# A change to a kernel

A Trainium2 kernel in raw Bass. Each change is traced through the code before it is run; then its result is given, and at the end why.

## The inputs

From the reference program:

~~~python
D_MODEL = 1024
BATCH = 1
SEQ = 512
DEPTH = 2
GRID_W = 64
Q_BLOCK = 128
RET_CHUNK = 128
NORM_EPS = 1e-6
DIFF_HEADS = 4
DIFF_HEAD_DIM = 64
DIFF_V_DIM = 2 * DIFF_HEAD_DIM
DIFF_WIDTH = DIFF_HEADS * DIFF_V_DIM
PARTIAL_ROT_DIM = DIFF_HEAD_DIM // 4
PARTIAL_ROPE_THETA = 500000.0
RET_HEADS = 4
RET_KEY_DIM = 128
RET_VAL_DIM = 128
RET_WIDTH = RET_HEADS * RET_VAL_DIM
RET_ROPE_THETA = 10000.0
GQA_Q_HEADS = 8
GQA_KV_HEADS = 2
GQA_GROUP = GQA_Q_HEADS // GQA_KV_HEADS
GQA_HEAD_DIM = 64
GQA_WIDTH = GQA_Q_HEADS * GQA_HEAD_DIM
AXIAL_DIM = GQA_HEAD_DIM // 2
AXIAL_ROPE_THETA = 10000.0
N_BRANCHES = 3
BRANCH_WIDTH = 512
D_FF = 4 * D_MODEL
IN_COLS = 7424
CTX_LEN = 256
D_MIX = D_MODEL
F_GROUPS = 4
F_GROUP_DIM = 64
F_WIDTH = F_GROUPS * F_GROUP_DIM
MLA_HEADS = 8
QK_NOPE_DIM = 64
QK_ROPE_DIM = 32
V_HEAD_DIM = 64
MLA_WIDTH = MLA_HEADS * V_HEAD_DIM
Q_LORA_RANK = 256
KV_LORA_RANK = 128
CONV_WIDTH = D_MIX - F_WIDTH - MLA_WIDTH
CONV_KERNEL = 31
N_MOD = 6
EPS = 1e-6
def setup_inputs(seed=0):
    out = dict(first_inputs(seed))
    for name, value in second_inputs(seed + 1).items():
        if name != "x":
            out[name + "_2"] = value
    return out
def setup_inputs(seed=0):
    import zlib
    import numpy as np
    out = dict(_drawn_inputs(seed))
    spreads = {}
    factors = {'diff_q_norm': 5.298,
     'diff_k_norm': 5.998,
     'diff_subln': 5.267,
     'ret_group_norm': 7.385,
     'gqa_q_norm': 8.0,
     'gqa_k_norm': 8.0,
     'ctx_2': 8.0,
     'c_ctx_2': 3.646,
     'b_mod_2': 5.203,
     'norm1_g_2': 8.0,
     'q_norm_g_2': 8.0,
     'w_uq_2': 3.764,
     'kv_norm_g_2': 8.0,
     'b_dw_2': 33.455,
     'conv_ln_g_2': 8.0,
     'conv_ln_b_2': 39.998,
     'norm2_g_2': 3.433}
    for name, (base, spread) in spreads.items():
        noise = np.random.default_rng([zlib.crc32(name.encode()), seed]).standard_normal(out[name].shape)
        drawn = base * np.exp(spread * noise) if base else spread * noise
        out[name] = __import__('jax').numpy.asarray(drawn.astype(out[name].dtype))
    for name, factor in factors.items():
        out[name] = (out[name] * factor).astype(out[name].dtype)
    return out
~~~

## The kernel

This version passes the check below. Parts that the changes do not touch are left out, as marked.

~~~python
import math
from contextlib import ExitStack
import numpy as np
import concourse.bass as bass
from concourse import mybir
F32 = mybir.dt.float32
F32R = mybir.dt.float32r
ACT = mybir.ActivationFunctionType
ALU = mybir.AluOpType
AX = mybir.AxisListType
P = 128
SEQ = 512
CTX = 256
ALL = SEQ + CTX
D = 1024
KT = D // P
DEPTH = 2
GRID_W = 64
NORM_EPS = 1e-6
HEAD_EPS = 1e-5
DIFF_HEADS, RET_HEADS, GQA_KV = 4, 4, 2
DIFF_Q, DIFF_K, DIFF_V = 0, 512, 1024
RET_Q, RET_K, RET_V, RET_G = 1536, 2048, 2560, 3072
GQA_Q, GQA_K, GQA_V = 3584, 4096, 4224
GATES = 4352
BRANCHES = 3
QUARTERS = 4
RAW = 4
PARTS = 4
TOEPLITZ = SEQ + SEQ - P
ROW = {}
# ... lines 32 to 39 left out
PARAM_ROWS = _at
MOD_COLS = 6 * KT
class Seq:
    def __init__(self):
        self.n = 0
    def __call__(self, count=1):
        self.n += count
        return self.n - count
class Step:
    def __init__(self, name, width=0, aux=None, branch=None, chunk=None, column=None, columns=None, d=None, dst=None,
                 gain=None, gate_reuse=None, h=None, hd=None, head=None, index=None, jt=None, kind=None, last=None,
                 layer=None, maps=None, n=None, norm=None, pair=None, part=None, qt=None, root=None, rope=None,
                 scale=None, score=None, slot=None, sq=None, t=None, table=None, tap=None, tile=None, tiles=None,
                 use=None, v=None, what=None):
        self.name, self.width = name, width
        self.aux, self.branch, self.chunk, self.column, self.columns, self.d = aux, branch, chunk, column, columns, d
        self.dst, self.gain, self.gate_reuse, self.h, self.hd, self.head = dst, gain, gate_reuse, h, hd, head
        self.index, self.jt, self.kind, self.last, self.layer, self.maps = index, jt, kind, last, layer, maps
        self.n, self.norm, self.pair, self.part, self.qt, self.root = n, norm, pair, part, qt, root
        self.rope, self.scale, self.score, self.slot, self.sq, self.t = rope, scale, score, slot, sq, t
        self.table, self.tap, self.tile, self.tiles, self.use, self.v = table, tap, tile, tiles, use, v
        self.what = what
def interleave(a, b):
    out, i, j = [], 0, 0
    while i < len(a) or j < len(b):
        if j >= len(b) or (i < len(a) and i * len(b) <= j * len(a)):
            out.append(a[i])
            i += 1
        else:
            out.append(b[j])
            j += 1
    return out
def flat(steps):
    return [s for item in steps for s in (item if isinstance(item, list) else [item])]
def head_schedule(layer, num):
    heads = [("gqa", 0), ("ret", 0), ("gqa", 1), ("diff", 0), ("diff", 1), ("ret", 1), ("diff", 2), ("ret", 2),
             ("diff", 3), ("ret", 3)]
    projected, attended, finished = [], [], []
    for kind, h in heads:
        hd = num["head"]()
        made, att, fin = [], [], []
        def project(use, columns, **more):
            made.append(Step("project", use=use, columns=columns, kind=kind, hd=hd, layer=layer, **more))
        def rope(dst, slot, table, gain=None):
            r = Step("rope", dst=dst, slot=slot, table=table, gain=gain, hd=hd)
            return r
        if kind == "diff":
            q = rope("q", 0, 0, ROW["diff_q_norm"] + layer)
            k = rope("k", 0, 0, ROW["diff_k_norm"] + layer)
            project("normed", DIFF_Q + P * h, rope=q)
            project("normed", DIFF_K + P * h, rope=k)
            made.append(Step("head_norm", rope=q))
            project("value", DIFF_V + P * h)
            made += [Step("rotate", rope=q), Step("head_norm", rope=k), Step("rotate", rope=k),
                     Step("value_turn", hd=hd)]
            units = [Step("score", maps=2, qt=t, hd=hd, kind=kind, h=h, layer=layer) for t in range(4)]
        elif kind == "ret":
            q, k = rope("q", 0, 1), rope("k", 0, 1)
            project("plain", RET_Q + P * h, rope=q, scale=1.0)
            project("plain", RET_K + P * h, rope=k, scale=P ** -0.5)
            made.append(Step("rotate", rope=q))
            project("value", RET_V + P * h)
            made.append(Step("rotate", rope=k))
            project("swish", RET_G + P * h)
            made.append(Step("value_turn", hd=hd))
            units = []
        else:
            q0, q1 = (rope("q", s, 2, ROW["gqa_q_norm"] + layer) for s in range(2))
            k = rope("k", 0, 2, ROW["gqa_k_norm"] + layer)
            project("normed", GQA_Q + 2 * P * h, rope=q0)
            project("normed", GQA_K + 64 * h, rope=k)
            made.append(Step("head_norm", rope=q0))
            project("value", GQA_V + 64 * h)
            made += [Step("rotate", rope=q0), Step("head_norm", rope=k)]
            project("normed", GQA_Q + 2 * P * h + P, rope=q1)
            made += [Step("rotate", rope=k), Step("value_turn", hd=hd), Step("head_norm", rope=q1),
                     Step("rotate", rope=q1)]
            units = [Step("score", maps=1, qt=t, hd=hd, kind=kind, h=h, part=j, layer=layer)
                     for j in range(4) for t in range(4)]
        if kind == "ret":
            att.append(Step("decay", h=h, layer=layer, hd=hd))
            att += [Step("ret_score", jt=t, hd=hd) for t in range(4)]
            att.append(Step("attend", hd=hd, kind=kind, h=h, layer=layer))
            fin = [Step("ret_mean", head=att[-1])]
        else:
            ahead = 1 if kind == "diff" else 2
            for unit in units[:ahead]:
                att.append([unit, Step("softmax", score=unit)])
            for n, unit in enumerate(units):
                done = [Step("weights", score=unit)]
                if n + ahead < len(units):
                    att.append(units[n + ahead])
                    done.append(Step("softmax", score=units[n + ahead]))
                att.append(done)
                if unit.qt == 3:
                    att.append(Step("attend", hd=hd, kind=kind, h=h, layer=layer,
                                    part=unit.part if kind == "gqa" else 0))
        if kind != "gqa":
            fin.append(Step("final", head=att[-1]))
        projected.append(made)
        attended.append(att)
        finished.append(fin)
    order = []
    n = len(heads)
    for i in range(n + 2):
        a = (finished[i - 2] if i >= 2 else []) + (attended[i - 1] if 1 <= i <= n else [])
        made = projected[i] if i < n else []
        if 1 <= i <= n:
            columns = range(MOD_COLS * (i - 1) // n, MOD_COLS * i // n)
            made = interleave(made, [Step("mod", layer=layer, column=c) for c in columns])
        parts = [[Step("part", index=i, head=s) for i in range(PARTS - 1)] if s.name == "project" else [] for s in made]
        order += flat(interleave(a, [step for s, before in zip(made, parts) for step in before + [s]]))
    return order
def number_steps(order, num, last):
    for s in order:
        if s.name == "part" and s.index == 0:
            s.head.chunk, s.head.tile = num["chunk"](), num["tile"]()
        elif s.name == "project":
            if s.use in ("normed", "plain"):
                s.rope.n, s.rope.tile, s.rope.normed = num["rope"](), s.tile, s.use == "normed"
            if s.use == "normed":
                s.rope.sq = num["sq"]()
            if s.use == "value":
                s.earlier_turn, last["value_tile"] = last["value_turn"], s.tile
            if s.use == "swish":
                s.swish, s.earlier_tile = num["swish"](), last["swish_tile"]
                last["swish_tile"] = s.tile
        elif s.name == "mod":
            s.chunk, s.tile = num["chunk"](), num["tile"]()
        elif s.name == "head_norm":
            s.rope.sum_aux, s.rope.root, s.rope.norm = num["aux"](), num["root"](), num["normed"]()
        elif s.name == "rotate":
            s.rope.rot_aux, s.rope.rot = num["aux"](), num["rot"]()
            s.rope.free_after = last.get(("attend", s.rope.hd - 2), -1)
            last["ropes", s.rope.hd] = s.rope.rot + 1
        elif s.name == "value_turn":
            s.turn, s.tile = num["turn"](), last["value_tile"]
            last["value_turn"] = s.turn
            s.free_after = last.get(("attend", s.hd - 2), -1)
        elif s.name == "decay":
            s.n, s.turns, s.atts = num["decay"](), num["turn"].n, num["attend"].n
        elif s.name == "score":
            if num["unit"].n % 2 and s.maps == 2:
                num["unit"]()
            s.unit, s.max = num["unit"](s.maps), num["max"](s.maps)
            s.ropes_done = last["ropes", s.hd]
        elif s.name == "softmax":
            sc = s.score
            s.earlier_turn = max([last.get(("turned", (sc.unit + m) % 4), -1) for m in range(sc.maps)])
        elif s.name == "ret_score":
            s.unit, s.att, s.decay = num["unit"](), num["attend"].n, num["decay"].n - 1
            s.ropes_done = last["ropes", s.hd]
            if s.jt == 0:
                s.decay = last["decay", s.hd]
        elif s.name == "weights":
            s.w, s.turn, s.att = num["w"](), num["turn"](), num["attend"].n
            for m in range(s.score.maps):
                last["turned", (s.score.unit + m) % 4] = s.turn
        elif s.name == "attend":
            s.att = num["attend"]()
            s.last_turn, s.last_unit = num["turn"].n - 1, num["unit"].n - 1
            last["attend", s.hd] = s.att
            if s.kind != "gqa":
                s.earlier_split = last["final"]
            if s.kind == "diff":
                s.final_sq = num["final_sq"]()
            elif s.kind == "gqa":
                s.gqa = num["gqa"]()
        elif s.name == "ret_mean":
            s.aux, s.mean = num["aux"](), num["mean"]()
            s.head.final_sq = num["final_sq"]()
        elif s.name == "final":
            s.aux, s.root, s.v = num["aux"](), num["root"](), num["split"]()
            last["final"] = s.v
        if s.name == "decay":
            last["decay", s.hd] = s.n
    return order
def gate_schedule(num):
    order, used = [], {}
    for pair in range(KT // 2):
        for n in range(BRANCHES):
            branch = Step("branch", n=n, pair=pair, chunk=num["chunk"](), aux=num["aux"](2))
            order.append(branch)
            for t in range(2):
                s = Step("gate", n=n, pair=pair, t=t, d=2 * pair + t, chunk=num["chunk"](), tile=num["tile"](),
                         branch=branch, gate_reuse=used.get(t))
                used[t] = branch.aux + t
                if n == BRANCHES - 1:
                    s.v = num["split"]()
                order.append(s)
    return order
MLA_HEADS = 8
PROBS = 3
QK = 96
IN_FOURIER, IN_Q, IN_KV, IN_KR, IN_CONV, IN_GATE = 0, 256, 512, 576, 672, 928
TAPS = 31
PAD = TAPS // 2
CONV_IN = 2 * PAD + SEQ + 2 * PAD + CTX
CONV_OUT = SEQ + 2 * PAD + CTX
def mixer_schedule(last):
    width = SEQ if last else ALL
    begin = []
    for use, column, slot in (("conv", IN_CONV, 0), ("conv_gate", IN_GATE, 0), ("conv", IN_CONV + P, 1),
                              ("conv_gate", IN_GATE + P, 1), ("fourier", IN_FOURIER, 0),
                              ("fourier", IN_FOURIER + P, 1), ("kv", IN_KV, 0), ("kr", IN_KR, 0), ("q", IN_Q, 0),
                              ("q", IN_Q + P, 1)):
        begin.append(Step("in", use=use, column=column, slot=slot, width=ALL if use in ("kv", "kr") else width))
    main = [Step("key_rotate"), Step("rank_norm", what="kv", tiles=1, width=ALL)]
    main += [Step("fourier_features", index=i) for i in range(2 if last else 3)]
    main.append(Step("rank_norm", what="q", tiles=2, width=width))
    main += [Step("fourier_positions", index=t, width=width) for t in range(2)] \
        + [Step("fourier_map", index=t, width=width) for t in range(2)]
    main += [Step("values", index=i) for i in range(3)]
    def head(h):
        return [Step("head_query", h=h, width=width), Step("head_key", h=h), Step("head_rotate", h=h, width=width)]
    main += head(0)
    late = []
    per_head = 4 if last else 6
    units = [Step("mla_score", h=h, qt=t) for h in range(MLA_HEADS) for t in range(per_head)]
    for unit in units[:2]:
        main.append([unit, Step("mla_softmax", score=unit)])
    attend = None
    for h in range(MLA_HEADS):
        early, rest = [], []
        for t in range(per_head):
            n = per_head * h + t
            steps = early if t < per_head - 2 else rest
            done = [Step("mla_weights", score=units[n])]
            ahead = []
            if n + 2 < len(units):
                ahead.append(units[n + 2])
                done.append(Step("mla_softmax", score=units[n + 2]))
            if attend:
                ahead.append(attend)
                attend = None
            steps += [ahead, done]
        attend = Step("mla_attend", h=h, width=width)
        steps = interleave(early, head(h + 1) if h + 1 < MLA_HEADS else []) + rest
        (main if h < MLA_HEADS - 2 else late).extend(steps)
    late.append(attend)
    taps = [Step("tap", tap=t) for t in range(TAPS)]
    finish = [Step("conv_mean", width=width), Step("conv_norm", width=width)] \
        + [Step("conv_map", t=t, width=width) for t in range(2)]
    return flat(begin + interleave(main, taps) + interleave(late, finish))
def number_mixer(order, num, mark):
    for s in order:
        if s.name == "in":
            s.chunk, s.tile = num["chunk"](), num["tile"]()
            if s.use == "conv_gate":
                s.conv = num["conv_in"]()
            mark[s.use, s.slot] = s.tile
        elif s.name in ("key_rotate", "head_query", "head_key", "head_rotate", "values", "fourier_features",
                        "fourier_positions", "fourier_map", "mla_score", "conv_map"):
            s.tile, s.ring = num["tile"](), num["ring"]()
            if s.name in ("fourier_map", "conv_map"):
                s.y = num["y"]()
            if s.name == "key_rotate":
                s.source = mark["kr", 0]
                s.key_rope = num["key_rope"]()
            if s.name == "head_query":
                s.ropes = num["mla_rope"].n
                mark["query"] = s.tile
            if s.name == "head_key":
                s.free_after = mark.get(("mla_attend", s.h - 2), -1)
                mark["key", s.h] = s.tile
            if s.name == "head_rotate":
                s.source, s.rope = mark["query"], num["mla_rope"]()
                s.free_after = mark.get(("mla_attend", s.h - 2), -1)
                mark["mla_rope", s.h] = s.rope
            if s.name == "mla_score":
                s.max = num["mla_unit"]()
                s.rope, s.key_tile = mark["mla_rope", s.h], mark["key", s.h]
            if s.name.startswith("fourier") or s.name == "values":
                mark[s.name, s.index] = s.tile
        elif s.name == "mla_softmax":
            s.earlier_turn = mark.get(("mla_turned", s.score.max % PROBS), -1)
        elif s.name == "rank_norm":
            s.sq, s.mid, s.root = num["sq"](s.tiles), num["mid"](), num["root"]()
            s.source = [mark[s.what, t] for t in range(s.tiles)]
            s.normed = num["rank_normed"](s.tiles)
            mark["normed", s.what] = s.normed + s.tiles
        elif s.name == "tap":
            s.conv = num["conv_in"].n
        elif s.name == "mla_weights":
            s.w, s.mid, s.att, s.made = num["mla_w"](), num["mid"](), num["mla_att"].n, num["mid_made"]()
            mark["mla_turned", s.score.max % PROBS] = s.mid
        elif s.name == "mla_attend":
            s.att, s.mid, s.y = num["mla_att"](), num["mid"].n, num["y"]()
            mark["mla_attend", s.h] = s.att
        elif s.name == "conv_mean":
            s.mid, s.conv, s.made = num["mid"](), num["conv_done"](), num["mid_made"]()
        elif s.name == "conv_norm":
            s.mid, s.root, s.conv, s.made = num["mid"](), num["root"](), num["conv_normed"](), num["mid_made"]()
    return order
class Plan:
    def __init__(self):
        num = self.num = {k: Seq() for k in (
            "max head chunk tile rope sq value swish aux root normed rot turn decay unit pair w attend final_sq "
            "conv_in mid_made conv_done conv_normed ring y key_rope mla_rope mla_unit mla_w mla_att mid rank_normed "
            "gqa mean split final gate norm norm_tile mlp_tile residual x_turn").split()}
        last = {"value_turn": -1, "swish_tile": -1, "final": -1}
        self.layers = []
        for layer in range(DEPTH):
            s = Step("layer", layer=layer)
            s.norm1 = self.norm(KT)
            s.heads = number_steps(head_schedule(layer, num), num, last)
            s.heads_split_end = num["split"].n
            s.gates = gate_schedule(num)
            s.gates_split_end, s.attends, s.gates_aux_end = num["split"].n, num["attend"].n, num["aux"].n
            s.out = self.linear(KT)
            s.norm2 = self.norm(KT)
            s.mlp = self.linear(2 * KT * QUARTERS)
            s.mlp.tile_m = num["mlp_tile"](KT * QUARTERS)
            self.layers.append(s)
        self.context_tile = num["tile"](2)
        self.param_mid = num["mid"]()
        num["mid_made"]()
        self.first_chunks, self.first_tiles = num["chunk"].n, self.context_tile
        mark, self.second = {}, []
        for layer in range(DEPTH):
            last_one = layer == DEPTH - 1
            s = Step("layer", layer=layer, last=last_one, width=SEQ if last_one else ALL)
            s.norm1 = self.norm(KT, "mid", ALL)
            s.mixer = number_mixer(mixer_schedule(last_one), num, mark)
            s.marks = dict(mark)
            s.mixed_tiles, s.mixed_atts = num["tile"].n, num["mla_att"].n
            s.out = self.linear(KT)
            s.norm2 = self.norm(KT, "mid", s.width)
            s.mlp = self.linear(2 * KT * QUARTERS)
            s.mlp.tile_m = num["mlp_tile"](KT * QUARTERS)
            self.second.append(s)
        self.final = self.norm(KT, "mid", SEQ)
        for parts, after in ((self.layers, None), (self.second, self.final)):
            for s, t in zip(parts, parts[1:] + [None]):
                s.next_norm = t.norm1 if t else after
        self.final_tile, self.final_ring = num["tile"](KT), num["ring"](KT)
        self.chunks = num["chunk"].n
        assert self.chunks % RAW == 0
    def norm(self, tiles, bank="aux", width=SEQ):
        n = self.num
        return Step("norm", tiles=tiles, width=width, sq=n["sq"](tiles), aux=n[bank](), root=n["root"](), v=n["split"](tiles),
                    chunk=n["chunk"].n, tile=n["tile"].n, norm=n["norm"]())
    def linear(self, tiles):
        n = self.num
        return Step("linear", tiles=tiles, chunk=n["chunk"](tiles), tile=n["tile"](tiles))
def constants():
    f = np.float32
    pos = np.arange(SEQ, dtype=f)
    def angles(p, dim, theta):
        inv = (f(theta) ** (-np.arange(0, dim, 2, dtype=f) / f(dim))).astype(f)
        return (p[:, None] * inv[None, :]).astype(f).astype(np.float64)
    def table(blocks):
        cos, sin = np.ones((P, SEQ)), np.zeros((P, SEQ))
        rot = np.zeros((P, P))
        for at, ang in blocks:
            n = ang.shape[1]
            for half in range(2):
                cos[at + half * n:at + (half + 1) * n] = np.cos(ang).T
                sin[at + half * n:at + (half + 1) * n] = np.sin(ang).T
            for j in range(n):
                rot[at + n + j, at + j] = -1.0
                rot[at + j, at + n + j] = 1.0
        return cos, sin, rot
    partial = angles(pos, 16, 500000.0)
    ret = angles(pos, P, 10000.0)
    row = angles(np.floor(pos / GRID_W), 32, 10000.0)
    col = angles(pos % GRID_W, 32, 10000.0)
    tables = [table([(0, partial), (64, partial)]), table([(0, ret)]),
              table([(0, row), (32, col), (64, row), (96, col)])]
    ropes = np.stack([t[i] for t in tables for i in range(2)]).astype(f)
    halves = np.kron(np.eye(2), np.ones((64, 64)))
    mats = np.stack([t[2] for t in tables] + [halves, np.ones((P, P))]).astype(f)
    x = np.arange(TOEPLITZ)[None, :] - (SEQ - P) - np.arange(P)[:, None]
    mask = np.kron(np.eye(2), np.ones((64, 1)))
    inv = (f(10000.0) ** (-np.arange(0, 16, 2, dtype=f) / f(16))).astype(f)
    ang = np.concatenate([np.floor(pos / GRID_W)[:, None] * inv, (pos % GRID_W)[:, None] * inv], axis=-1)
    ang = ang.astype(f).astype(np.float64)
    mcos, msin, mrot = np.ones((P, SEQ)), np.zeros((P, SEQ)), np.zeros((P, P))
    for half in range(2):
        mcos[64 + 16 * half:80 + 16 * half, :SEQ] = np.cos(ang).T
        msin[64 + 16 * half:80 + 16 * half, :SEQ] = np.sin(ang).T
    for j in range(16):
        mrot[80 + j, 64 + j] = -1.0
        mrot[64 + j, 80 + j] = 1.0
    w = 2 * np.pi * np.outer(np.arange(64), np.arange(64)) / 64
    features = np.concatenate([np.kron(np.eye(2), np.cos(w)), np.kron(np.eye(2), np.sin(w))], axis=1)
    w = 2 * np.pi * (np.outer(np.arange(SEQ), np.arange(SEQ)) % SEQ) / SEQ
    second = {"mla_ropes": np.stack([mcos, msin]).astype(f), "mats2": np.stack([np.ones((P, P)), mrot]).astype(f),
              "dft_features": features.astype(f), "dft_positions": np.stack([np.cos(w), -np.sin(w)]).astype(f)}
    return {**second, "ropes": ropes, "mats": mats, "lag": x.astype(f), "halves_mask": mask.astype(f)}
def build(nc, a, out):
    plan = Plan()
    ctx = ExitStack()
    with ctx:
        def sb(name, shape, dt=F32, scope=ctx):
            return scope.enter_context(nc.sbuf_tensor(name, shape, dt))
        def sem(name):
            return ctx.enter_context(nc.semaphore(name))
        wraw = sb("wraw", [P, RAW, 1024])
        whi = sb("whi", [P, 2, 1024], F32R)
        wlo = sb("wlo", [P, 2, 1024], F32R)
        ident = sb("ident", [P, P])
        ones_row = sb("ones_row", [1, P])
        one = sb("one", [P, 1])
        par = sb("par", [P, P])
        decays = sb("decays", [P, DEPTH * 2 * RET_HEADS])
        neg_lam = sb("neg_lam", [P, DEPTH])
        par_mod = sb("par_mod", [P, 2 * MOD_COLS])
        par_dw = sb("par_dw", [P, DEPTH * TAPS * 2])
        mod = sb("mod", [P, DEPTH, MOD_COLS, 2])
        silu = sb("silu", [P, KT, 2])
        silu_parts = sb("silu_parts", [P, KT, 4], F32R)
        one_scope = ExitStack()
        h = sb("h", [P, KT, SEQ], scope=one_scope)
        mats = sb("mats", [P, 5, P], scope=one_scope)
        uhi = sb("uhi", [P, KT, SEQ], F32R, one_scope)
        ulo = sb("ulo", [P, KT, SEQ], F32R, one_scope)
        bhi = sb("bhi", [P, 12, SEQ], F32R, one_scope)
        blo = sb("blo", [P, 12, SEQ], F32R, one_scope)
        mhi, mlo = bhi[:, 0:KT], blo[:, 0:KT]
        sq = sb("sq", [P, 2, SEQ], scope=one_scope)
        root = sb("root", [P, 2, SEQ], scope=one_scope)
        rawb = sb("rawb", [P, 2, SEQ], scope=one_scope)
        vst = rawb
        ropes = sb("ropes", [P, 6, SEQ], scope=one_scope)
        lag = sb("lag", [P, TOEPLITZ], scope=one_scope)
        halves_mask = sb("halves_mask", [P, 2], scope=one_scope)
        small = sb("small", [P, 16 + 8 + 4], scope=one_scope)
        negmax = sb("negmax", [P, 4], scope=one_scope)
        sums = sb("sums", [P, 4], scope=one_scope)
        inv = sb("inv", [P, 4], scope=one_scope)
        first_scope = ExitStack()
        prow = sb("prow", [P, P], scope=first_scope)
        drow = sb("drow", [1, DEPTH * 2 * RET_HEADS], scope=first_scope)
# ... lines 474 to 540 left out
        mla_ropes = sb("mla_ropes", [P, 2, SEQ])
        wuq = sb("wuq", [P, 2, MLA_HEADS * QK])
        wukv = sb("wukv", [P, 8, P])
        wfour = sb("wfour", [P, 2, 2 * P])
# ... lines 545 to 548 left out
        ps = ctx.enter_context(nc.psum_tensor("ps", [P, 8, 512], F32))
        AUX, SCORE, TURN, ATT = 2, 4, 6, 7
# ... lines 551 to 586 left out
        def bank_wait(eng, sems, n):
            if n >= 2:
                eng.wait_ge(sems[n % 2], n // 2)
        def bank_done(eng, sems, n):
            eng.wait_ge(sems[n % 2], n // 2 + 1)
        def buffer_wait(eng, s, n, depth=2):
            if n >= depth:
                eng.wait_ge(s, n - depth + 1)
        def ring(n):
            return ps[:, 2 * (n % 2):2 * (n % 2) + 2, :].rearrange("p b c -> p (b c)")
        mid = ps[:, 4:6, :].rearrange("p b c -> p (b c)")
        def pieces(width, first=0):
            return [(lo, min(lo + 512, width)) for lo in range(first, width, 512)]
        @block.sync
        def _(sp):
            sp.dma_start(xrow[:, :, :], a["x"][0].rearrange("(t p) d -> p t d", p=P)).then_inc(x_in, 16)
            def rows(name, view, at=0, width=P):
                n = view.shape[0]
                sp.dma_start(prow[ROW[name]:ROW[name] + n, at:at + width], view).then_inc(param_in, 16)
                return 1
            n = 0
            for name in ("attn_norm", "mlp_norm", "ret_group_norm", "norm1_g_2", "norm2_g_2", "q_norm_g_2",
# ... lines 609 to 625 left out
            def slot(chunk):
                if chunk >= RAW:
                    sp.wait_ge(w_split, chunk - RAW + 1)
                return chunk % RAW
            def column_chunk(chunk, w, column):
                r = slot(chunk)
                sp.dma_start(wraw[:, r, :].rearrange("p (k c) -> p k c", c=P),
                             w[:, column:column + P].rearrange("(k p) c -> p k c", p=P)).then_inc(raw_in[r], 16)
# ... lines 634 to 650 left out
            for s in plan.layers:
                l = s.layer
                for step in s.heads:
                    if step.name == "mod":
                        column_chunk(step.chunk, a["w_mod_2"][step.layer], P * step.column)
                    if step.name != "project":
                        continue
                    if step.kind == "gqa" and step.columns >= GQA_K:
                        r = slot(step.chunk)
                        src = a["w_in"][l][:, step.columns:step.columns + 64].rearrange("(k p) c -> p k c", p=P)
# ... lines 661 to 713 left out
        def _(pool):
# ... lines 715 to 722 left out
            def split(i, r):
                pool.wait_ge(raw_in[r], 16 * i + 16)
                if not isinstance(i, int) or RAW * i + r >= 2:
                    pool.wait_ge(chunk_done, RAW * i + r - 1)
                pool.tensor_tensor(whi[:, r % 2], wraw[:, r], ones, ALU.mult).then_inc(w_hi, 1)
                pool.wait_ge(w_hi, RAW * i + r + 1)
                pool.tensor_tensor(wlo[:, r % 2], wraw[:, r], whi[:, r % 2].bitcast(F32), ALU.subtract)\
                    .then_inc(w_split, 1)
            def splits(first, end):
                while first < end and first % RAW:
                    split(first // RAW, first % RAW)
                    first += 1
                with pool.Fori(first // RAW, end // RAW) as i:
                    for r in range(RAW):
                        split(i, r)
                for chunk in range(RAW * (end // RAW), end):
                    split(chunk // RAW, chunk % RAW)
            def taps(l):
                total, product = cacc[:, 1, :], tapped[:, 0:CONV_OUT]
                def weight(tap):
                    at = 2 * TAPS * l + 1 + 2 * tap
                    g = par_dw[:, at:at + 1] if isinstance(tap, int) else par_dw[:, bass.ds(at, 1)]
                    return g.broadcast_to([P, CONV_OUT])
                pool.wait_ge(conv_in, 2 * (l + 1))
                done = TAPS * l
                pool.tensor_tensor(product, cu[:, 1, 0:CONV_OUT], weight(0), ALU.mult).then_inc(tap_made, 1)
                pool.wait_ge(tap_made, done + 1)
                b = ROW["b_dw_2"] + 2 * l + 1
                pool.tensor_tensor(total, product, par[:, b:b + 1].broadcast_to([P, CONV_OUT]), ALU.add)\
                    .then_inc(tap_added, 1)
                with pool.Fori(1, TAPS) as tap:
                    pool.wait_ge(tap_added, tap + done)
                    pool.sem_inc(pool_passed, 1)
                    pool.tensor_tensor(product, cu[:, 1, bass.ds(tap, CONV_OUT)], weight(tap), ALU.mult)\
                        .then_inc(tap_made, 1)
                    pool.wait_ge(tap_made, tap + (done + 1))
                    pool.tensor_tensor(total, total, product, ALU.add).then_inc(tap_added, 1)
            for r in range(RAW):
                split(0, r)
            first = RAW
            for s in plan.second:
                end = max(step.chunk for step in s.mixer if step.name == "in") + 1
                splits(first, end)
                taps(s.layer)
                first = end
            splits(first, plan.chunks)
        @block.tensor
        def _(pe):
            def chunk_product(bank, slot, width, tile, x_hi, x_lo, ks, part=None, split=None):
# ... lines 772 to 774 left out
                for i, k in enumerate(ks):
                    if part is not None and i not in part:
                        continue
                    if split is not None:
# ... lines 779 to 781 left out
                    last = pe.matmul(bank, wls[:, i], x_hi[:, k], start=False, stop=(i == n - 1))
                return last
            pe.wait_ge(x_in, 16)
            pe.wait_ge(pool_const, 4)
# ... lines 786 to 798 left out
            def norm(n):
                pe.wait_ge(sq_used, n.sq + n.tiles)
                bank_wait(pe, aux_free, n.aux)
                pe.matmul(ps[:, AUX + n.aux % 2], mats[:, 4, :], root[:, n.root % 2], start=True, stop=True)\
                    .then_inc(norm_summed, 1)
# ... lines 804 to 930 left out
            def wide_chunk_product(out, slot, x_hi, x_lo, width, split=None):
                whs = whi[:, slot].rearrange("p (k c) -> p k c", c=P)
                wls = wlo[:, slot].rearrange("p (k c) -> p k c", c=P)
                for lo, hi in pieces(width):
                    for k in range(KT):
                        if split is not None and lo == 0:
                            pe.wait_ge(lo_ready, split + k + 1)
                        pe.matmul(out[:, lo:hi], whs[:, k], x_hi[:, k, lo:hi], start=(k == 0), stop=False)
                        pe.matmul(out[:, lo:hi], whs[:, k], x_lo[:, k, lo:hi], start=False, stop=False)
                        last = pe.matmul(out[:, lo:hi], wls[:, k], x_hi[:, k, lo:hi], start=False, stop=(k == KT - 1))
                return last
            for b in range(2):
                bank_done(pe, bank_evac, plan.first_tiles - 2 + b)
# ... lines 944 to 955 left out
            def wide_norm(n):
                pe.wait_ge(sq_used, n.sq + n.tiles)
                pe.wait_ge(mid_evac, n.aux)
                for lo, hi in pieces(n.width):
                    last = pe.matmul(mid[:, lo:hi], mats2[:, 0, :], root2[:, lo:hi], start=True, stop=True)
                last.then_inc(norm_summed, 1)
            for s in plan.second:
                wide_norm(s.norm1)
                pe.wait_ge(static_in, 64 * (s.layer + 1))
                for step in s.mixer:
# ... lines 966 to 997 left out
                    elif name == "fourier_positions":
# ... lines 999 to 1003 left out
                        for k in range(4):
                            for i in range(2):
                                last = pe.matmul(ring(step.tile)[:, 0:SEQ], pq[:, k, at + P * i:at + P * (i + 1)],
                                                 dft[:, i, k, :], start=(k == i == 0), stop=(k == 3 and i == 1))
                        if not s.last:
                            for k in range(2):
# ... lines 1010 to 1068 left out
                    elif name == "mla_attend":
# ... lines 1070 to 1082 left out
                        last.then_inc(mla_attended, 1)
                    elif name == "conv_mean":
                        pe.wait_ge(conv_summed, step.conv + 1)
                        pe.wait_ge(tap_added, TAPS * (s.layer + 1))
# ... lines 1087 to 1092 left out
                        last.then_inc(mid_done, 1)
                    elif name == "conv_norm":
                        pe.wait_ge(conv_sq, step.conv + 1)
                        pe.wait_ge(mid_evac, step.mid)
# ... lines 1097 to 1100 left out
                        last.then_inc(mid_done, 1)
                    elif name == "conv_map":
                        pe.wait_ge(conv_out, s.layer + 1)
                        bank_wait(pe, bank_evac, step.tile)
# ... lines 1105 to 1145 left out
        def _(act):
            def load_exp_and_log():
                act.preload_act_table_set("natural_log_exp_and_others")
# ... lines 1149 to 1166 left out
            def root_of(n_root, aux, count, eps, use):
                if n_root >= 2:
                    act.wait_ge(*root_uses[n_root - 2])
                root_uses[n_root] = use
                r = root[:, n_root % 2]
                act.activation(r, ps[:, AUX + aux % 2], ACT.Ln, scale=1.0 / count, bias=eps).then_inc(aux_free[aux % 2], 1)
                bank_done(act, aux_free, aux)
                act.activation(r, r, ACT.Exp, scale=-0.5).then_inc(rstd_ready, 1)
            def squares(n, first, dst, src):
                with act.Fori(0, KT // 2) as i:
                    for b in range(2):
                        tile, slot = first + b, (n.sq + b) % 2
                        act.wait_ge(bank_evac[tile % 2], i + (tile // 2 + 1))
                        act.wait_ge(sq_used, 2 * i + (n.sq + b - 1))
                        act.sem_inc(act_passed, 1)
                        act.activation(dst[:, slot:slot + 1, 0:n.width], src[:, bass.ds(2 * i + b, 1), 0:n.width],
                                       ACT.Square).then_inc(sq_ready, 1)
            def norm(n):
                act.wait_ge(norm_summed, n.norm + 1)
                root_of(n.root, n.aux, D, NORM_EPS, (v_ready, n.v + n.tiles))
                if n.chunk:
                    act.wait_ge(chunk_done, n.chunk)
                for j in range(n.tiles):
                    act.wait_ge(v_ready, n.v + j + 1)
                    act.activation(uhi[:, j], vst[:, (n.v + j) % 2], ACT.Copy).then_inc(hi_ready, 1)
# ... lines 1192 to 1313 left out
            def wide_root(n_root, mid_use, count, width, eps, use):
                act.wait_ge(*root_uses[n_root - 1])
                root_uses[n_root] = use
                r = root2[:, 0:width]
                act.activation(r, mid[:, 0:width], ACT.Ln, scale=1.0 / count, bias=eps).then_inc(mid_evac, 1)
                act.wait_ge(mid_evac, mid_use + 1)
                act.activation(r, r, ACT.Exp, scale=-0.5).then_inc(rstd_ready, 1)
            def wide_norm(n, shift=None):
                act.wait_ge(norm_summed, n.norm + 1)
                wide_root(n.root, n.aux, D, n.width, NORM_EPS, (v_ready, n.v + n.tiles))
                act.wait_ge(chunk_done, n.chunk)
                for j in range(n.tiles if shift else 0):
                    act.wait_ge(v_ready, n.v + j + 1)
                    for v, (lo, hi) in enumerate(pieces(n.width)):
                        last = act.activation(u2hi[:, j, lo:hi], vst2[:, (n.v + j) % 2, lo:hi], ACT.Identity,
                                              bias=mod[:, shift[0], shift[1] + j, v:v + 1])
                    last.then_inc(hi_ready, 1)
            def conv_parts(width):
                return [(lo, hi, lo + 2 * PAD if lo else 0) for lo, hi in pieces(width)]
            n = plan.second[0].norm1
            for b in range(2):
# ... lines 1335 to 1339 left out
            for s in plan.second:
                l = s.layer
                wide_norm(s.norm1, (l, 0))
                for step in s.mixer:
                    name, w = step.name, step.width
                    if name == "in":
                        act.wait_ge(chunk_done, step.chunk + 1)
                        src = ring(step.tile)
                        done = bank_evac[step.tile % 2]
                        if step.use == "conv":
                            act.wait_ge(conv_zero, l + 1)
                            for at, (lo, hi) in zip((PAD, SEQ + 3 * PAD), pieces(w)):
                                last = act.activation(cu[:, step.slot, at:at + hi - lo], src[:, lo:hi], ACT.Copy)
                            last.then_inc(done, 1)
                        elif step.use == "conv_gate":
                            if step.conv:
                                act.wait_ge(conv_in, step.conv)
                            act.activation(vst2[:, 0, 0:w], src[:, 0:w], ACT.Sigmoid).then_inc(done, 1)
                            load_exp_and_log()
                        else:
                            dst = {"fourier": zf[:, step.slot], "q": cq[:, step.slot], "kv": ckv, "kr": vst2[:, 1]}[step.use]
                            act.activation(dst[:, 0:w], src[:, 0:w], ACT.Copy).then_inc(done, 1)
                    elif name == "rank_norm":
                        for j in range(step.tiles):
# ... lines 1364 to 1375 left out
                    elif name == "fourier_positions":
                        act.wait_ge(ring_done, step.ring + 1)
                        act.activation(zf[:, step.index, 0:w], ring(step.tile)[:, 0:w], ACT.Copy)\
                            .then_inc(bank_evac[step.tile % 2], 1)
                    elif name in ("fourier_map", "conv_map"):
                        act.wait_ge(ring_done, step.ring + 1)
                        tile = step.index if name == "fourier_map" else 6 + step.t
# ... lines 1383 to 1419 left out
                    elif name == "mla_attend":
# ... lines 1421 to 1423 left out
                        act.activation(yhi[lo:lo + 64, 2 + step.h // 2, 0:w], src[:, 0:w], ACT.Copy).then_inc(y_hi, 1)
                    elif name == "conv_mean":
                        act.wait_ge(mid_evac, step.mid + 1)
                        for t in range(2):
                            for lo, hi, at in conv_parts(w):
                                last = act.activation(cu[:, t, lo:hi], cacc[:, t, at:at + hi - lo], ACT.Square)
                        last.then_inc(conv_sq, 1)
                    elif name == "conv_norm":
                        act.wait_ge(mid_done, step.made + 1)
                        wide_root(step.root, step.mid, 2 * P, w, NORM_EPS, (conv_y, l + 1))
# ... lines 1434 to 1467 left out
        def _(dve):
            dve.sem_inc(m_lo, 2)
            links = [0]
            def link(ins):
                links[0] += 1
                ins.then_inc(dve_linked, 1)
                dve.wait_ge(dve_linked, links[0])
# ... lines 1475 to 1502 left out
            def inverse_root(n_root):
                dve.wait_ge(rstd_ready, n_root + 1)
            def rest(n, dst, hi, v=None):
                dve.wait_ge(hi_ready, n + 1)
                dve.tensor_tensor(dst, vst[:, n % 2] if v is None else v, hi.bitcast(F32), ALU.subtract).then_inc(lo_ready, 1)
            def clear_sum(n, place):
                before = root_uses.get(n.root - (2 if place is root else 1))
                if before:
                    dve.wait_ge(*before)
                total = root[:, n.root % 2] if place is root else root2[:, 0:n.width]
                link(dve.memset(total, 0.0))
                return total
            def sum_square(n, total, squared, i, b):
                slot = (n.sq + b) % 2
                dve.wait_ge(sq_ready, 2 * i + (n.sq + b + 1))
                if not isinstance(i, int) or n.sq + b + 2 * i > 0:
                    dve.wait_ge(sq_used, 2 * i + (n.sq + b))
                dve.tensor_tensor(total, total, squared[:, slot, 0:n.width], ALU.add).then_inc(sq_used, 1)
            def norm(n, gain):
                inverse_root(n.root)
                for j in range(n.tiles):
                    buffer_wait(dve, lo_ready, n.v + j)
                    dve.scalar_tensor_tensor(vst[:, (n.v + j) % 2], h[:, j], par[:, gain + j:gain + j + 1],
                                             root[:, n.root % 2], ALU.mult, ALU.mult).then_inc(v_ready, 1)
                    if j:
                        rest(n.v + j - 1, ulo[:, j - 1], uhi[:, j - 1])
                rest(n.v + n.tiles - 1, ulo[:, n.tiles - 1], uhi[:, n.tiles - 1])
# ... lines 1530 to 1533 left out
            for s in plan.layers:
                l = s.layer
                norm(s.norm1, ROW["attn_norm"] + KT * l)
                for step in s.heads:
                    if step.name == "project" and step.use == "swish":
                        dve.wait_ge(swish_ready, step.swish + 1)
                        dve.tensor_tensor(gateb[:, step.hd % 2], gateb[:, step.hd % 2], ps[:, step.tile % 2], ALU.mult)\
# ... lines 1541 to 1591 left out
                    elif step.name == "weights":
# ... lines 1593 to 1604 left out
                        else:
                            dve.tensor_scalar(w, probs[:, us[0]], inv[:, us[0]:us[0] + 1], None, ALU.mult)\
                                .then_inc(weights_ready, 1)
                    elif step.name == "attend" and step.kind == "gqa":
                        lo = 64 * (step.part % 2)
                        tile = 8 + 2 * step.h + step.part // 2
# ... lines 1611 to 1686 left out
            def wide_inverse_root(n_root, width):
                dve.wait_ge(rstd_ready, n_root + 1)
                return root2[:, 0:width]
            def wide_norm(n, l, which):
                r = wide_inverse_root(n.root, n.width)
                def rest(j):
                    dve.wait_ge(hi_ready, n.v + j + 1)
                    for v, (lo, hi) in enumerate(pieces(n.width)):
                        shift = mod[:, l, 3 * KT * which + j, v:v + 1]
                        last = dve.scalar_tensor_tensor(u2lo[:, j, lo:hi], vst2[:, (n.v + j) % 2, lo:hi], shift,
                                                        u2hi[:, j, lo:hi].bitcast(F32), ALU.add, ALU.subtract)
                    last.then_inc(lo_ready, 1)
# ... lines 1699 to 1707 left out
            def conv_parts(width):
                return [(lo, hi, lo + 2 * PAD if lo else 0) for lo, hi in pieces(width)]
            def add_tile(s, n, j, which):
                for v, (lo, hi) in enumerate(pieces(s.width)):
                    hj = hh[:, bass.ds(j, 1), lo:hi]
                    gate = mod[:, s.layer, bass.ds(KT * which + j, 1), v:v + 1]
                    last = dve.scalar_tensor_tensor(hj, ring(n)[:, lo:hi].unsqueeze(1), gate, hj, ALU.mult, ALU.add)
                last.then_inc(bank_evac[n % 2], 1)
# ... lines 1716 to 1720 left out
            for s in plan.second:
# ... lines 1722 to 1724 left out
                for step in s.mixer:
                    name, w = step.name, step.width
                    if name == "in" and step.use == "conv_gate":
                        bank_done(dve, bank_evac, step.tile)
                        bank_done(dve, bank_evac, step.tile - 1)
# ... lines 1730 to 1746 left out
                    elif name == "rank_norm":
                        r = wide_inverse_root(step.root, w)
                        for j in range(step.tiles):
                            x = cq[:, j, 0:w] if step.what == "q" else ckv[:, 0:w]
                            g = ROW["q_norm_g_2"] + 2 * l + j if step.what == "q" else ROW["kv_norm_g_2"] + l
                            dve.scalar_tensor_tensor(x, x, par[:, g:g + 1], r, ALU.mult, ALU.mult).then_inc(rank_normed, 1)
                    elif name in ("fourier_map", "conv_map"):
                        dve.wait_ge(y_hi, step.y + 1)
                        tile = step.index if name == "fourier_map" else 6 + step.t
# ... lines 1756 to 1792 left out
                    elif name == "tap":
# ... lines 1794 to 1806 left out
                        else:
                            links[0] += 1
                            last_tap = links[0]
                            ins.then_inc(dve_linked, 1)
                    elif name == "conv_mean":
                        dve.wait_ge(mid_done, step.made + 1)
                        for t in range(2):
# ... lines 1814 to 1816 left out
                        last.then_inc(mid_evac, 1)
                    elif name == "conv_norm":
                        r = wide_inverse_root(step.root, w)
                        for t in range(2):
# ... lines 1821 to 1865 left out
SECOND_DMAS = 6
PARAM_DMAS = 11 + 2 + 1 + 8 + 4 + 4
CONST_DMAS = 4
def kernel(**inputs):
# ... lines 1870 to 1873 left out
    for name, value in {**inputs, **constants()}.items():
        value = np.ascontiguousarray(value)
        arrays[f"in_{name}"] = value
        aps[name] = nc.dram_tensor(f"in_{name}", value.shape, mybir.dt.from_np(value.dtype),
                                   kind="ExternalInput").ap()
    out = nc.dram_tensor("out", (1, SEQ, D), F32, kind="ExternalOutput").ap()
    build(nc, aps, out)
    return run_bass_kernel_spmd(nc, [arrays], core_ids=[0]).results[0]["out"]
~~~

## The check

Each version is built for the chip and then run in the instruction-level simulator with its race detector on. The run must end, and the outputs must be finite and agree with the reference within bounds. A version can fail by a data race, a semaphore race, a deadlock, NaN or inf, wrong values, a read of memory that it has not written, or a refusal by the build. The simulator fills memory that was never written with NaN and refuses most reads of bytes that still belong to an earlier tile.

## Change 1, to the kernel above

~~~diff
--- before.py
+++ after.py
@@ -230,6 +230,7 @@
     return order
 MLA_HEADS = 8
 PROBS = 3
+FINISH_HEAD = 4
 QK = 96
 IN_FOURIER, IN_Q, IN_KV, IN_KR, IN_CONV, IN_GATE = 0, 256, 512, 576, 672, 928
 TAPS = 31
@@ -254,6 +255,8 @@
         return [Step("head_query", h=h, width=width), Step("head_key", h=h), Step("head_rotate", h=h, width=width)]
     main += head(0)
     late = []
+    finish = [Step("conv_mean", width=width), Step("conv_norm", width=width)] \
+        + [Step("conv_map", t=t, width=width) for t in range(2)]
     per_head = 4 if last else 6
     units = [Step("mla_score", h=h, qt=t) for h in range(MLA_HEADS) for t in range(per_head)]
     for unit in units[:2]:
@@ -272,15 +275,15 @@
             if attend:
                 ahead.append(attend)
                 attend = None
+            if t == 2 or (t == 3 and h == FINISH_HEAD + 2):
+                done += finish[h - FINISH_HEAD + t - 2:h - FINISH_HEAD + t - 1] if h >= FINISH_HEAD else []
             steps += [ahead, done]
         attend = Step("mla_attend", h=h, width=width)
         steps = interleave(early, head(h + 1) if h + 1 < MLA_HEADS else []) + rest
-        (main if h < MLA_HEADS - 2 else late).extend(steps)
+        (main if h < FINISH_HEAD else late).extend(steps)
     late.append(attend)
     taps = [Step("tap", tap=t) for t in range(TAPS)]
-    finish = [Step("conv_mean", width=width), Step("conv_norm", width=width)] \
-        + [Step("conv_map", t=t, width=width) for t in range(2)]
-    return flat(begin + interleave(main, taps) + interleave(late, finish))
+    return flat(begin + interleave(main, taps) + late)
 def number_mixer(order, num, mark):
     for s in order:
         if s.name == "in":
~~~

### Trace

1. The diff by hunk.
 - Hunk 1 adds the constant `FINISH_HEAD = 4`.
 - Hunk 2 builds `finish` (conv_mean, conv_norm, conv_map t=0, conv_map t=1) before the head loop. These are four Step objects.
 - Hunk 3 appends slices of `finish` to `done`, and sends heads 0..3 instead of 0..5 to `main`. It touches the numbers for tile, ring, y, mid and root, and the placement of taps.
 - Hunk 3 also drops `interleave(late, finish)` and uses `late` alone.

2. Do all taps still precede conv_mean? The list is `begin + interleave(main, taps) + late`, and the first finish step sits in head 4, which is in `late`. All 31 taps are therefore emitted before it on the DVE queue. PE's conv_mean has `pe.wait_ge(conv_summed, step.conv + 1)` and `pe.wait_ge(tap_added, TAPS * (s.layer + 1))`. Pool's taps increment `tap_added` 31 times per layer (one before the loop, then tap 1..30). The wait covers Pool's half, and the condition is reachable.

3. Slices, run by hand with index h - 4 + t - 2.
 - h=4, t=2: `finish[0:1]`, conv_mean.
 - h=5, t=2: `finish[1:2]`, conv_norm.
 - h=6, t=2: `finish[2:3]`, conv_map t=0.
 - h=6, t=3: the second arm holds, since h == FINISH_HEAD + 2, giving 2+1 = 3, `finish[3:4]`, conv_map t=1.
 - h=7, t=2: the first arm `t == 2` holds and h >= 4, so the bounds are 3 and 4: `finish[3:4]` again.
 For h below 4 the conditional expression gives `[]`, so no negative slice occurs. Is the h=7 slice empty? No: `finish` has four entries, so index 3 exists. The same conv_map t=1 object enters the order twice.

4. Effect on numbering. `number_mixer` walks the order and sets `s.tile, s.ring = num["tile"](), num["ring"]()` and `s.y = num["y"]()` at each visit. Being one object, it keeps only the second visit's numbers, and both emissions use them. The first visit's tile, ring and y numbers belong to no emitted work.

5. The distance between visits in layer 0, where per_head = 6. For h=6 the `early` list has 8 items (t=0..3) and head(7) has 3. `interleave` takes the head items after early items 1, 3 and 6, so all three precede item 7, the `done` of t=3. After that come the scores (7,0) in t=4, (7,1) in t=5, (7,2), (7,3) and (7,4) with units (7,0), (7,1), (7,2), each in `ahead`. That is five ring tiles before the second visit. mla_attend takes no tile number. If the first visit drew T0 and R0, the scores take T0+1..T0+5, and the object ends with T0+6 and R0+6.

6. PE at the first emission: `bank_wait(pe, bank_evac, step.tile)` becomes `wait_ge(bank_evac[T0 % 2], (T0+6)//2)`, that is T0//2 + 3. Tiles of that parity already produced are those below T0, which supply T0//2 evacuations. The three missing increments belong to numbers T0, T0+2 and T0+4. T0 is never produced separately, and T0+2 and T0+4 are scores behind this wait on PE's own in-order stream.

7. Can another engine supply them? ACT at its first emission of conv_map does `act.wait_ge(ring_done, step.ring + 1)`, i.e. R0+7, while the ring products issued so far reach only R0. DVE for conv_map does `dve.wait_ge(y_hi, step.y + 1)` with the later y, which needs ACT to proceed. The score evacuations are in left-out lines, but they need products PE has not issued. PE, ACT and DVE all stop.

8. Could chunk accounting refuse the build first? `assert self.chunks % RAW == 0` counts chunks. conv_map draws none, so this check is unaffected.

9. Earlier moved steps: conv_mean and conv_norm each appear once, and draw `mid` and `made` in list order after mla_weights. conv_norm's PE waits `conv_sq` and `mid_evac` at `step.mid`. ACT's root2 write waits `root_uses[n_root - 1]`. ACT squares into `cu` only after `mid_evac` at `step.mid + 1`, which follows DVE's conv_mean, which follows `mid_done`. PE's product for that waited for Pool's taps. Those orders hold as printed. The operand details of these steps on PE and DVE are partly left out, so they are not judged further.

10. Weighing: the repeated conv_map is certain on every schedule and stops layer 0 in head 6, before any output is written. Nothing printed shows an earlier race. The forecast is a circular wait, PE on `bank_evac` and ACT on `ring_done`, which ends as a deadlock.

Verdict before the run: it deadlocks (chance of passing: 2 in 100).

### Result

The version deadlocked.

~~~text
DeadlockException: Deadlock detected!
simulate(): machine quiescent with 35 timeline(s) still parked — deadlock:
  core 0 I-10399: parked on SemWait { wait: SyncWait { sync_type: semaphore, id: 120, ant_name: Some("bank_evac0"), wait_mode: sem_ge_imm, wait_value: Some(228), wait_reg: None }, receive_overhead_ns: 29 }
  core 0 I-1388: parked on SemWait { wait: SyncWait { sync_type: semaphore, id: 106, ant_name: Some("chunk_done"), wait_mode: sem_ge_reg, wait_value: None, wait_reg: Some("Pool_tmp_1385") }, receive_overhead_ns: 35 }
  core 0 I-14529: parked on SemWait { wait: SyncWait { sync_type: semaphore, id: 168, ant_name: Some("ring_done"), wait_mode: sem_ge_imm, wait_value: Some(85), wait_reg: None }, receive_overhead_ns: 8 }
  core 0 I-18484: parked on SemWait { wait: SyncWait { sync_type: semaphore, id: 171, ant_name: Some("y_hi"), wait_mode: sem_ge_imm, wait_value: Some(12), wait_reg: None }, receive_overhead_ns: 7 }
[cut]
~~~

## Trying a fix

Step 3 found the repeated conv_map. With steps 6 and 7, `bank_evac0` 228 is PE's wait for T0 = 450, `ring_done` 85 is ACT's R0+7 with R0 = 78, and `y_hi` 12 is DVE's wait. A cap on h leaves one visit; the message is cut.

~~~diff
--- before.py
+++ after.py
@@ -276,5 +276,5 @@
                 ahead.append(attend)
                 attend = None
-            if t == 2 or (t == 3 and h == FINISH_HEAD + 2):
+            if (t == 2 and h <= FINISH_HEAD + 2) or (t == 3 and h == FINISH_HEAD + 2):
                 done += finish[h - FINISH_HEAD + t - 2:h - FINISH_HEAD + t - 1] if h >= FINISH_HEAD else []
             steps += [ahead, done]
~~~

Head 7 now adds nothing, so each of the four finish objects is emitted and numbered once, in both layers. Both tile and ring counts fall by one per layer, and all later numbers are drawn from the same counters. The remaining risk is that the earlier place of conv_mean, conv_norm and the maps meets a buffer or a semaphore order in left-out lines. The printed waits follow list order, so a pass is likely. Chance of passing: 84 in 100.

The patched version passed the check.

The pass confirms that the cap closes the deadlock and that the moved conv_mean, conv_norm and both conv_maps run among heads 4 to 6 in the simulator; the patched version was not run on a chip. The patch cures the fault, gives up no part of the change and adds no wait. The forecast's remaining risk concerned left-out lines, and the check found no fault in them.

## Why change 1 failed

The rule comes from the code: `number_mixer` writes its numbers into the Step object itself, so an object may stand in the order only once. Before the change, `interleave(late, finish)` took each element of `finish` exactly once. A chip would hang too (not run), since the Trainium skill's page on debugging hangs lists unsatisfiable semaphore waits as a cause.

The trace in hindsight. The forecast was right, by the true cause. Step 3 decided it by finding `finish[3:4]` taken twice, step 4 supplied the overwriting, and steps 5 to 7 the gap of six.

Step 1 is wrong on one count, which decides nothing: `root` numbers do not change. In a mixer only the rank_norms and conv_norm draw one, and both rank_norms still come before conv_norm.

Step 5 has one slip: "item 7, the `done` of t=3". Counted from 1, as in its "after early items 1, 3 and 6", item 7 is the `ahead` of t=3, and its `done` is item 8. The count of five scores between the visits stands.

Step 7 rested on left-out lines for the score evacuations, and step 9 left operand details open. The patched version settles that the moved conv_mean and conv_norm can run among the heads in the simulator.

To carry over. When a schedule change places mutable step objects by slice arithmetic inside a loop, list every (h, t) that satisfies the condition and check that each object is taken exactly once, because a second numbering pass overwrites the first and makes the earlier waits ask for later counts.
